# A change to a kernel

A Trainium2 kernel in raw Bass. Each change is traced through the code before it is run; then its result is given, and at the end why.

## The inputs

From the reference program:

~~~python
D_MODEL = 1024
BATCH = 1
SEQ = 256
DEPTH = 2
GRID_W = 64
CTX_LEN = 256
HEAD_DIM = 64
ATTN_SCALE = HEAD_DIM ** -0.5
BLOCK = 128
N_MIX_HEADS = D_MODEL // HEAD_DIM
A_HEADS = N_MIX_HEADS // 2
A_KV_HEADS = A_HEADS // 4
A_WINDOW = 128
B_HEADS = N_MIX_HEADS - A_HEADS
NA_KH_MAX = 8
NA_KW = 16
NA_QCOLS = 16
NA_KCOLS = 32
C_HEADS = D_MODEL // (2 * HEAD_DIM)
C_VDIM = 2 * HEAD_DIM
ROPE_THETA = 10000.0
ROPE_AXIS_DIM = HEAD_DIM // 2
FF_DIM = 256 * math.ceil(8 * D_MODEL / (3 * 256))
N_EXPERTS = 8
TOP_K = 2
EXPERT_FF = 7 * D_MODEL // 2
LN_EPS = 1e-5
N_EVEN = (DEPTH + 1) // 2
N_ODD = DEPTH // 2
DN_ALPHA = (2 * DEPTH) ** 0.25
DN_BETA = (8 * DEPTH) ** -0.25
MASK_VALUE = -1e30
A_Q = A_HEADS * HEAD_DIM
A_KV = A_KV_HEADS * HEAD_DIM
B_W = B_HEADS * HEAD_DIM
AB_SPLITS = [A_Q, A_Q + A_KV, A_Q + 2 * A_KV, A_Q + 2 * A_KV + B_W, A_Q + 2 * A_KV + 2 * B_W]
AB_IN = A_Q + 2 * A_KV + 3 * B_W
AB_OUT = A_Q + B_W
C_QK = C_HEADS * 2 * HEAD_DIM
~~~

The reference program's inputs, by name, type and shape:

~~~text
x: float32 [1, 256, 1024]
c: float32 [1, 1024]
ctx: float32 [1, 256, 1024]
c_ctx: float32 [1024]
w_mod: float32 [2, 1024, 6144]
b_mod: float32 [2, 6144]
ln_g: float32 [2, 2, 1024]
ln_b: float32 [2, 2, 1024]
w_in_ab: float32 [1, 1024, 2304]
w_out_ab: float32 [1, 1024, 1024]
sink_a: float32 [1, 8]
rpb_b: float32 [1, 8, 15, 31]
w_in_c: float32 [1, 1024, 3072]
w_out_c: float32 [1, 1024, 1024]
lam_c: float32 [1, 4, 64]
subln_c: float32 [1, 128]
w_ffn_up: float32 [1, 1024, 5632]
w_ffn_down: float32 [1, 2816, 1024]
w_router: float32 [1, 1024, 8]
w_exp_up: float32 [1, 8, 1024, 7168]
w_exp_down: float32 [1, 8, 3584, 1024]
~~~

## The kernel

This version passes the check below. Parts that the changes do not touch are left out, as marked.

~~~python
import math
from contextlib import ExitStack
import numpy as np
import concourse.bass as bass
from concourse import mybir
F32 = mybir.dt.float32
F32R = mybir.dt.float32r
U32 = mybir.dt.uint32
I32 = mybir.dt.int32
ALU = mybir.AluOpType
ACT = mybir.ActivationFunctionType
AX = mybir.AxisListType
P = 128
D = 1024
KT = D // P
SEQ = 256
CTX = 256
BLK = 4
TOK = BLK * P
DEPTH = 2
HD = 64
# ... lines 22 to 26 left out
C_HEADS = 8
# ... lines 28 to 33 left out
EFF = 3584
EFT = EFF // P
EPS = 1e-5
ALPHA = (2 * DEPTH) ** 0.25
SCALE = HD ** -0.5
MASK = -1e30 / SCALE
LAM_INIT = 0.8 - 0.6 * math.exp(-0.3)
CW = 2048
NB_MOD = 6 * D // 512
N_MOD = NB_MOD * 2
MOD_ATT, MOD_GAP = 8, 2
# ... lines 45 to 50 left out
C_ID, C_ROT, C_MA, C_MB, C_COS, C_SIN, C_IOTA, C_ADD = 0, 128, 256, 768, 832, 1088, 1344, 1352
# ... lines 52 to 74 left out
    half = HD // 2
# ... lines 76 to 95 left out
def trunk(nc, x, ctx_in, vecs, consts, item_consts, w_mod, ln_g, ln_b, w_in_ab, w_out_ab, sink_a, rpb, w_in_c,
          w_out_c, lam_c, subln, w_up, w_down, w_router, w_eup, w_edown, out):
    ctx = ExitStack()
    with ctx:
        base = 16512
        def sb(name, shape, dt, off):
            return nc.alloc_sbuf_tensor_at(name, shape, dt, offset=base + off)
        def sem(name):
            return ctx.enter_context(nc.semaphore(name))
        K = 1024
        X = sb("X", [P, BLK, D], F32, 0)
        HH = sb("HH", [P, KT, TOK], F32R, 16 * K)
        HL = sb("HL", [P, KT, TOK], F32R, 32 * K)
# ... lines 109 to 112 left out
        CN = sb("CN", [P, C_ALL], F32, 112 * K)
# ... lines 114 to 116 left out
        VT = sb("VT", [P, 112], F32, o); o += 448
        ST = sb("ST", [P, KT, 2], F32, o); o += 64
        STS = sb("STS", [P, KT, 4], F32R, o); o += 128
# ... lines 120 to 126 stand in the diff
        assert o <= R0, o
        F = sb("F", [P, KT, TOK], F32, R0)
        QT = sb("QT", [P, 8, TOK], F32, R0)
        KTT = sb("KTT", [P, 8, TOK], F32, R0 + 16 * K)
# ... lines 131 to 140 stand in the diff
        GH = sb("GH", [P, 2, 2, TOK], F32R, R0 + 44 * K)
        GL = sb("GL", [P, 2, 2, TOK], F32R, R0 + 52 * K)
        T = sb("T", [P, 2, 512], F32, R0 + 60 * K)
        GATE = sb("GATE", [P, 2, D], F32, R0 + 64 * K)
        LNR = sb("LNR", [P, 2, D], F32, R0 + 72 * K)
# ... lines 146 to 165 left out
        MX = lambda g: SM[:, (g % 2) * 8:(g % 2) * 8 + 8]
        MM = lambda g: SM[:, 16 + (g % 2) * 4:20 + (g % 2) * 4]
        NM = lambda g: SM[:, 24 + (g % 2) * 4:28 + (g % 2) * 4]
        SU = lambda g: SM[:, 32 + (g % 2) * 4:36 + (g % 2) * 4]
        SD = lambda g: SM[:, 40 + (g % 2) * 4:44 + (g % 2) * 4]
        SE = lambda g: SM[:, 48 + (g % 2) * 4:52 + (g % 2) * 4]
# ... lines 172 to 179 stand in the diff
        SQ = SM[:, 156:160]
        RS = SM[:, 160:164]
        NMR = SM[:, 164:168]
        LG = SM[:, 176:184]
# ... lines 184 to 194 left out
        PS = ctx.enter_context(nc.psum_tensor("PS", [P, 8, 512], F32))
        fbias = nc.dram_tensor("bias_rows", [B_HEADS * DR, GRID_W, ZL], F32, kind="Internal").ap()
        ident = CN[:, C_ID:C_ID + P]
# ... lines 198 to 205 left out
        for n0 in (0, 256, 512, 768, 1024, 1280, 1536):
# ... lines 207 to 255 left out
        s_small = sem("small_inputs_landed")
# ... lines 257 to 272 left out
        s_modc = sem("mod_columns_ready")
        s_zero = sem("zero_tile_ready")
# ... lines 275 to 282 left out
        s_qdr = sem("projection_copied")
        s_rps = sem("rotated_in_psum")
        s_rope = sem("rope_done")
        s_sc = sem("scores_in_psum")
        s_scd = sem("scores_copied")
        s_nm = sem("negative_max_ready")
        s_sink = sem("sink_exp_done")
        s_exp = sem("exp_done")
        s_cmb = sem("difference_ready")
        s_ptp = sem("probs_transposed")
        s_ptc = sem("probs_transposed_copied")
        s_ops = sem("attention_in_psum")
        s_osb = sem("attention_copied")
        s_ob = sem("attention_block_ready")
# ... lines 297 to 302 stand in the diff
        s_gate = sem("gate_rows_ready")
        s_lnr = sem("norm_rows_landed")
# ... lines 305 to 351 left out
        groups = [[(b, g) for b in range(4) for g in range(4)], [(b, g) for b in (2, 3) for g in range(4)]]
        NG0 = len(groups[0])
        assert 2 * MOD_ATT == NG0 and MOD_ATT + 2 * MOD_GAP == NB_MOD
        g_base = [0, NG0]
        pt_base = [0, 4 * NG0]
        NPT = 4 * NG0 + 2 * len(groups[1])
        def n_keys(l, b):
            return CTX if l == 0 and b < 2 else TOK
# ... lines 360 to 365 stand in the diff
        y_read = [0, 8, 16, 20]
        y_before = [0, 8, 8, 12]
        NT0 = 4 + 1 + 4 + 4 + 4 + 4
        NT1 = 8 + 8 + 8
        def head_of(l, g, j):
            if l == 1:
                return 2 * g + j // 2, j % 2, 2 * g + j // 2
            if g < 2:
                h = 4 * g + j
# ... lines 375 to 382 stand in the diff
            if g < 2:
                return V0[:, :, g * HD:(g + 1) * HD]
            h = 4 * (g - 2) + j
            return V0[:, :, P + h * HD:P + (h + 1) * HD]
# ... lines 387 to 396 left out
        N_ROPE0, N_ROPE = 6, 6 + 16
# ... lines 398 to 466 left out
        def _(sp):
# ... lines 468 to 491 left out
            with sp.Fori(0, n_items) as i:
                e = sp.value_load(TAB[0:1, bass.ds(i + 24, 1)], min_val=0, max_val=NE - 1)
                for q, (what, st, half) in enumerate(order):
# ... lines 495 to 498 left out
                    else:
                        n0 = st * 512 + (EFF if what == "u" else 0)
# ... lines 501 to 503 left out
            for b in (2, 3):
                sp.wait_ge(s_ln, ln_before[3] + b - 1)
                sp.dma_start(out[0, (b - 2) * P:(b - 1) * P, :], X[:, b, :]).then_inc(s_out, 16)
            sp.wait_ge(s_out, 32)
        @block.gpsimd
        def _(gp):
            gp.memset(ZP[:, :], 0.0).then_inc(s_zp, 1)
            gp.memset(ZERO[:, :], 0.0).then_inc(s_zero, 1)
            for b in range(2):
                gp.dma_start(X[:, b, :], ctx_in[0, b * P:(b + 1) * P, :]).then_inc(s_x, 16)
# ... lines 514 to 520 stand in the diff
                             rpb[0, h, KH_MAX - ROWS:KH_MAX - ROWS + DR]).then_inc(s_zpl, 16)
            gp.wait_ge(s_zpl, 16 * B_HEADS)
            gp.wait_ge(s_modused, N_MOD)
            rows = ZP[:, 0:ZL]
            gp.dma_start(fbias, rows.unsqueeze(1).to_broadcast([B_HEADS * DR, GRID_W, ZL])).then_inc(s_fb, 16)
            gp.wait_ge(s_fb, 16)
            fb = fbias.rearrange("(h r) c z -> r h (c z)", h=B_HEADS)
            for r in range(ROWS):
                for kr in range(ROWS):
                    src = fb[kr - r + ROWS - 1][:, GRID_W - 1:GRID_W - 1 + GRID_W * (ZL - 1)]
                    src = src.rearrange("h (c y) -> c h y", y=ZL - 1)[:, :, 0:GRID_W]
                    p0 = (r % 2) * GRID_W
                    gp.dma_start(BIAS[p0:p0 + GRID_W, r // 2, :, kr * GRID_W:(kr + 1) * GRID_W], src)\
# ... lines 534 to 540 stand in the diff
                gp.dma_start(LNR[:, 1, :], ln_b[p // 2, p % 2].partition_broadcast(P)).then_inc(s_lnr, 16)
                if p == 2:
                    gp.dma_start(CM[:, :], item_consts).then_inc(s_cm, 16)
                    gp.dma_start(WR[:, :, :], w_router[0].rearrange("(k p) e -> p k e", p=P)).then_inc(s_wr, 16)
        @block.tensor
        def _(pe):
            mm = nc.tensor.matmul
# ... lines 548 to 553 left out
            def mod_columns(n, bank):
                pe.wait_ge(s_modrow, n + 1)
                for j in range(4):
                    at = (n % NB_MOD * 4 + j) * 2
                    row, add = (mod_row(n, 4), CN[0:4, C_ADD:C_ADD + 2]) if n < NB_MOD else \
                        (mod_row(n), CN[0:2, C_ID:C_ID + 2])
                    last = mm(PS[:, bank, at:at + 2], row[:, j, :], add, start=True, stop=True)
                return last
# ... lines 562 to 630 left out
            def project(l):
# ... lines 632 to 676 left out
                for nh in range(1 if l == 0 else 2):
                    for b in range(BLK):
                        if t[0] + b - t0 >= PB:
                            pe.wait_ge(s_qdr, t[0] + b - PB + 1)
                    for kh in range(2):
# ... lines 682 to 689 left out
                                last.then_inc(s_qps, 1)
                        if kh == 0:
# ... lines 692 to 754 stand in the diff
                                                       OSB[:, (half * 4 + j) * P:(half * 4 + j + 1) * P], ident)
                    last.then_inc(s_otp, 1)
                def mod_between(i):
                    if i % 2 == 0 and i >= 2:
                        if i >= 4:
                            pe.wait_ge(s_otr, i // 4)
# ... lines 761 to 783 stand in the diff
                        pe.wait_ge(s_gate, 4 if l == 0 else 10)
                        if l == 0:
                            pe.wait_ge(s_modc, 1 + MOD_ATT)
# ... lines 787 to 874 left out
            def turn(i, st):
                pe.wait_ge(s_mrd, i * NST + (st + 2))
                if st == 0:
                    pe.wait_ge(s_myd, i * 4 + 4)
                else:
                    pe.wait_ge(s_at, i * NST + st)
                for j in range(4):
                    last = nc.tensor.transpose(PS[:, 6, j * P:(j + 1) * P], AF[:, st % 2, j * P:(j + 1) * P],
                                               ident)
                last.then_inc(s_tp, 1)
            def experts():
# ... lines 886 to 944 left out
                pe.wait_ge(s_gev, n_items * 2 + 2)
                pe.wait_ge(s_gtc, n_items)
# ... lines 947 to 953 stand in the diff
            ffn()
# ... lines 955 to 961 stand in the diff
            experts()
        @block.scalar
        def _(act):
            fn = nc.scalar.activation
            done = [0]
            def split(upto):
                for c in range(done[0], min(upto, C_MOE)):
# ... lines 969 to 973 left out
                    fn(WH[:, c % 2, :], raw("weight", c), ACT.Copy).then_inc(s_hi, 1)
                    done[0] = c + 1
            act.wait_ge(s_vtc, 1)
            for s in range(2):
                fn(ST[:, :, s], VT[:, 96 + 8 * s:104 + 8 * s], ACT.Silu).then_inc(s_silu, 1)
# ... lines 979 to 995 left out
            def h_phase(h):
# ... lines 997 to 999 left out
                for dt in range(KT):
                    act.wait_ge(s_hps, 8 * h + dt + 1)
                    for s, lo in ((1, 0), (0, CTX)):
                        if h == 3 and s == 1:
                            continue
                        last = fn(F[:, dt, lo:lo + 256], PS[:, dt % 4, lo:lo + 256], ACT.Identity,
                                  bias=MODC[:, l, seg * 8 + dt, s:s + 1],
                                  scale=MODC[:, l, (seg + 1) * 8 + dt, s:s + 1])
                    last.then_inc(s_hf, 1)
            def project(l):
                t = 0 if l == 0 else NT0
                for c, tiles in projection(l):
                    split(c + 2)
                    for cols, dst in tiles:
                        act.wait_ge(s_qps, t + 1)
                        if isinstance(dst, str):
                            for kv in range(A_KV):
                                for half in range(2):
                                    last = fn(KTT[half * HD:(half + 1) * HD, kv, :],
                                              PS[kv * HD:(kv + 1) * HD, tile_bank(l, t), cols], ACT.Copy)
                            last.then_inc(s_qdr, 1)
# ... lines 1021 to 1077 stand in the diff
                    for half in range(2):
                        act.wait_ge(s_gps, n + 1)
                        fn(GATE[:, s, half * 512:(half + 1) * 512], PS[:, 4 + s * 2 + half, :], ACT.Copy)\
                            .then_inc(s_gate, 1)
                        n += 1
            def norm(p):
                n0 = NB_MOD + MOD_ATT + p * MOD_GAP
# ... lines 1085 to 1088 left out
                fn(SQ[:, 0:n], SV[:, 0:n], ACT.Sqrt).then_inc(s_std, 1)
                act.wait_ge(s_rs, p + 1)
                for i, b in enumerate(ln_blocks(p)):
                    fn(X[:, b, :], X[:, b, :], ACT.Identity, bias=NMR[:, i:i + 1], scale=RS[:, i:i + 1])\
                        .then_inc(s_xh, 1)
                if p < 2:
                    mod_row_out(n0 + 1, (n0 + 1) % 2)
# ... lines 1096 to 1102 stand in the diff
                norm(2 * l)
            split(2)
            mixer(0)
            h_phase(1)
            gates(1)
            for st in range(FT // 2):
                cg = C_UP + 2 * st
                split(cg + 2)
                for j in range(2):
# ... lines 1112 to 1114 left out
                    fn(T[:, j, :], PS[:, st % 2 * 4 + j, :], ACT.Silu).then_inc(s_silg, 1)
# ... lines 1116 to 1185 left out
        def _(dve):
# ... lines 1187 to 1191 left out
            def link(ins):
                ins.then_inc(chain_sem[0], 1)
                chain[0] += 1
                dve.wait_ge(chain_sem[0], term[0] + chain[0])
            def split(upto):
                for c in range(done[0], min(upto, C_MOE)):
                    dve.wait_ge(s_hi, c + 1)
                    v.tensor_tensor(WL[:, c % 2, :], raw("weight", c), WH[:, c % 2, :].bitcast(F32),
                                    ALU.subtract).then_inc(s_lo, 1)
# ... lines 1201 to 1207 left out
            for m in range(N_MOD):
                dve.wait_ge(s_mhi, m + 1)
                v.tensor_tensor(WL[:, m % 2, :], raw("mod", m), WH[:, m % 2, :].bitcast(F32),
                                ALU.subtract).then_inc(s_mlo, 1)
            dve.wait_ge(s_small, 48)
            lp = LAMP[:, :].rearrange("p (a b c) -> p a b c", a=2, b=2)
# ... lines 1214 to 1220 stand in the diff
                    link(v.tensor_scalar(at, at, 1.0, None, ALU.add))
            mod_batches = [0]
            def mod_columns(n0, n1, bank):
                mod_batches[0] += 1
                dve.wait_ge(s_modcol, mod_batches[0])
                l, nb = divmod(n0, NB_MOD)
                nb, ne = nb * 4, (nb + n1 - n0) * 4
                ps = PS[:, bank, nb * 2:ne * 2].rearrange("p (n s) -> p n s", s=2)
                v.tensor_tensor(MODC[:, l, nb:ne, :], ps, VT[:, l * 48 + nb:l * 48 + ne].unsqueeze(2)
                                .to_broadcast([P, ne - nb, 2]), ALU.add).then_inc(s_modc, 1)
# ... lines 1231 to 1240 left out
            def h_phase(h):
                toks = slice(0, TOK)
                for dt in range(KT):
                    dve.wait_ge(s_hf, 8 * h + dt + 1)
                    link(v.tensor_copy(HH[:, dt, toks], F[:, dt, toks]))
                    v.tensor_tensor(HL[:, dt, toks], F[:, dt, toks], HH[:, dt, toks].bitcast(F32),
                                    ALU.subtract).then_inc(s_hr, 1)
            def rope(l, i):
                cos, sin = CN[:, C_COS:C_COS + SEQ], CN[:, C_SIN:C_SIN + SEQ]
                for n, tt, j in rope_tiles(l, i):
                    t = tt[:, j, CTX:TOK]
                    dve.wait_ge(s_rps, n + 1)
                    if n >= 1:
                        dve.wait_ge(s_rope, n)
# ... lines 1255 to 1280 stand in the diff
                            add = CN[:, C_MA + (b - 2) * SEQ:C_MA + (b - 1) * SEQ] if g < 2 else \
                                BIAS[:, b - 2, 4 * (g - 2) + j, :]
                            v.tensor_tensor_reduce(out=S[:, gi % 2, j, CTX:TOK], in0=PS[:, u % 2, CTX:TOK], in1=add,
                                                   scale=SCALE, scalar=-3e38, op0=ALU.add, op1=ALU.max,
                                                   accum_out=mx[:, 2 * j:2 * j + 1])
                            v.tensor_tensor_reduce(out=S[:, gi % 2, j, 0:CTX], in0=PS[:, u % 2, 0:CTX],
                                                   in1=ZERO[:, 0:CTX], scale=SCALE, scalar=-3e38, op0=ALU.add,
                                                   op1=ALU.max, accum_out=mx[:, 2 * j + 1:2 * j + 2])\
                                .then_inc(s_scd, 1)
                        else:
                            v.tensor_tensor_reduce(out=S[:, gi % 2, j, 0:nk], in0=PS[:, u % 2, 0:nk],
                                                   in1=ZERO[:, 0:nk], scale=SCALE, scalar=-3e38, op0=ALU.add,
                                                   op1=ALU.max, accum_out=mx[:, j:j + 1]).then_inc(s_scd, 1)
                    dve.wait_ge(s_scd, 4 * gi + 4)
                    top = MX(gi)[:, 0:4]
# ... lines 1296 to 1337 stand in the diff
                    link(v.scalar_tensor_tensor(r[:, :, 1], r[:, :, 1], LAM, sums[:, :, 0], ALU.mult, ALU.mult))
                    for h in range(2):
# ... lines 1340 to 1375 stand in the diff
                for i, b in enumerate(bs):
                    half = slice(nh * 512, (nh + 1) * 512)
# ... lines 1378 to 1383 left out
                    v.scalar_tensor_tensor(X[:, b, half], X[:, b, half], ALPHA, TMP[:, :],
                                           ALU.mult, ALU.add).then_inc(s_yread, 1)
                    dve.wait_ge(s_yread, y_read[p] + nh * len(bs) + i + 1)
                    link(v.bn_stats(ST6[:, i, nh * 6:nh * 6 + 6], X[:, b, half]))
            def norm(p):
# ... lines 1389 to 1398 left out
                for i, b in enumerate(bs):
# ... lines 1400 to 1402 left out
                    v.tensor_tensor(xb, xb, LNR[:, 1, :], ALU.add).then_inc(s_ln, 1)
                if p < 2:
                    n0 = NB_MOD + MOD_ATT + p * MOD_GAP
                    mod_columns(n0, n0 + MOD_GAP, 3)
            def mixer(l):
                h_phase(2 * l)
                for i, (c, _) in enumerate(projection(l)):
                    split(c + 2)
                    if i >= 1:
                        rope(l, i - 1)
# ... lines 1413 to 1419 stand in the diff
                split(c0 + 5)
                residual(2 * l, 1)
# ... lines 1422 to 1425 left out
            for st in range(FT // 2):
                cg = C_UP + 2 * st
                split(cg + 3)
                for j in range(2):
# ... lines 1430 to 1433 left out
                    v.tensor_tensor(GT[:, 2 * st + j, :], T[:, j, :], PS[:, st % 2 * 4 + 2 + j, :],
                                    ALU.mult).then_inc(s_mul, 1)
# ... lines 1436 to 1564 left out
~~~

## The check

Each version is built for the chip and then run in the instruction-level simulator with its race detector on. The run must end, and the outputs must be finite and agree with the reference within bounds. A version can fail by a data race, a semaphore race, a deadlock, NaN or inf, wrong values, a read of memory that it has not written, or a refusal by the build. The simulator fills memory that was never written with NaN and refuses most reads of bytes that still belong to an earlier tile. The race detector takes semaphore waits and drains, with what follows from them, as order. Queue order serves between TensorE's matmuls and transposes, except in the row-tile case below; on another engine it does not order a compute instruction's write after an earlier compute instruction's read, whatever the distance. It also counts as data races, when nothing orders them, two engines on one PSUM bank and 32-partition quadrant, reads included; two matmuls from different row tiles of one tiling mode into one bank and quadrant; and two Pool instructions in which different Q7 cores both read or both write the same 16 partitions, the cores being counted from each operand's start partition. A wait on an engine's compute instruction covers its earlier compute instructions. Most reads of SBUF or PSUM bytes last written under another tensor's name are refused, padding included.

## Change 1, to the kernel above

~~~diff
--- before.py
+++ after.py
@@ -120,7 +120,7 @@
         MODC = sb("MODC", [P, DEPTH, 48, 2], F32, o); o += 768
         SINK = sb("SINK", [P, A_HEADS], F32, o); o += 32
         LAMP = sb("LAMP", [P, 4 * HD], F32, o); o += 1024
-        SUBL = sb("SUBL", [P, P], F32, o); o += 512
+        SUBC = sb("SUBC", [P, 1], F32, o); o += 32
         SM = sb("SM", [P, 512], F32, o); o += 2048
         IDX = sb("IDX", [P, 8], U32, o); o += 32
         R0 = 125 * K
@@ -131,10 +131,11 @@
         V0 = sb("V0", [P, BLK, 640], F32, R0 + 32 * K)
         BIAS = sb("BIAS", [P, 2, B_HEADS, SEQ], F32, R0 + 42 * K)
         V1 = sb("V1", [P, BLK, D], F32, R0 + 32 * K)
-        TQ = sb("TQ", [P, D], F32, R0 + 48 * K)
+        TQ = sb("TQ", [P, P], F32, R0 + 48 * K)
         S = sb("S", [P, 2, 4, 512], F32, R0 + 58 * K)
         PT = sb("PT", [P, 2, 512], F32, R0 + 74 * K)
         OSB = sb("OSB", [P, D], F32, R0 + 78 * K)
+        OSBX = sb("OSBX", [P, D], F32, R0 + 52 * K)
         VR = sb("VR", [112, P], F32, R0 + 62 * K)
         ZP = sb("ZP", [B_HEADS * DR, ZL + 1], F32, R0 + 64 * K)
         GT = sb("GT", [P, FT, TOK], F32, R0)
@@ -172,8 +173,8 @@
         RI = lambda g: SM[:, 56 + (g % 2) * 4:60 + (g % 2) * 4]
         LT = SM[:, 64:72]
         LAM = SM[:, 72:73]
-        SS = SM[:, 80:88]
-        SS2 = SM[:, 88:96]
+        SS = lambda q: SM[:, 256 + 16 * q:264 + 16 * q]
+        SR2 = lambda q: SM[:, 264 + 16 * q:272 + 16 * q]
         ST6 = SM[:, 96:144].rearrange("p (b s) -> p b s", b=4)
         MV = SM[:, 144:152].rearrange("p (b s) -> p b s", b=4)
         SV = SM[:, 152:156]
@@ -297,6 +298,7 @@
         s_otp = sem("attention_block_transposed")
         s_oth = sem("attention_hi_ready")
         s_otr = sem("attention_split")
+        s_sqa = sem("group_squares_summed")
         s_ssq = sem("square_sums_ready")
         s_ssr = sem("square_sums_rooted")
         s_gps = sem("gate_rows_in_psum")
@@ -360,6 +362,14 @@
         def pts_before(gi):
             return 4 * gi if gi <= NG0 else 4 * NG0 + 2 * (gi - NG0)
         turn_banks = (6, 5)
+        S1_BANKS = (0, 1, 7, 6)
+        NG1 = len(groups[1])
+        def turn1_bank(q, half):
+            return 6 if q == 1 and half == 1 else 5
+        def pv_cols(i, j):
+            return slice(i % 2 * 256 + j * P, i % 2 * 256 + (j + 1) * P)
+        def osb1(q):
+            return OSB if q == 0 else OSBX
         def ln_blocks(p):
             return (0, 1, 2, 3) if p < 2 else (2, 3)
         ln_before = [0, 4, 8, 10, 12]
@@ -375,8 +385,6 @@
                 return h // 2, h % 2, g
             h = 4 * (g - 2) + j
             return 4 + h // 2, h % 2, 2 + h // 2
-        def score_bank(l, u):
-            return u % 2 if l == 0 else (0, 1, 7)[u % 3]
         def values(l, g, j):
             if l == 1:
                 return V1[:, :, (2 * g + j) * P:(2 * g + j + 1) * P]
@@ -514,7 +522,7 @@
                 gp.dma_start(X[:, 2 + b, :], x[0, b * P:(b + 1) * P, :]).then_inc(s_x, 16)
             gp.dma_start(SINK[:, :], sink_a[0].partition_broadcast(P)).then_inc(s_small, 16)
             gp.dma_start(LAMP[:, :], lam_c[0].rearrange("a b -> (a b)").partition_broadcast(P)).then_inc(s_small, 16)
-            gp.dma_start(SUBL[:, :], subln[0].partition_broadcast(P)).then_inc(s_small, 16)
+            gp.dma_start(SUBC[:, :], subln[0].rearrange("(p o) -> p o", o=1)).then_inc(s_small, 16)
             gp.wait_ge(s_zp, 1)
             for h in range(B_HEADS):
                 gp.dma_start(ZP[h * DR:(h + 1) * DR, GRID_W - NKW:GRID_W - NKW + DC],
@@ -534,7 +542,7 @@
                         .then_inc(s_bl, 16)
             for p in range(4):
                 if p % 2 == 0:
-                    gp.wait_ge(s_otr, 4 if p == 0 else 6)
+                    gp.wait_ge(s_otr, 4 if p == 0 else 8)
                 else:
                     gp.wait_ge(s_ln, ln_before[p])
                 gp.dma_start(LNR[:, 0, :], ln_g[p // 2, p % 2].partition_broadcast(P)).then_inc(s_lnr, 16)
@@ -692,63 +700,51 @@
                             last.then_inc(s_khalf, 1)
                         c += 1
                     t[0] += BLK
-            def attention(l):
-                gs = groups[l]
-                pe.wait_ge(s_qdr, NT0 if l == 0 else NT0 + NT1)
-                pe.wait_ge(s_rope, N_ROPE0 if l == 0 else N_ROPE)
+            def attention0():
+                gs = groups[0]
+                pe.wait_ge(s_qdr, NT0)
+                pe.wait_ge(s_rope, N_ROPE0)
                 def scores(gi, b, g, units):
-                    nk = n_keys(l, b)
+                    nk = n_keys(0, b)
                     for j in units:
                         u = 4 * gi + j
-                        if l == 0 and u >= 2:
+                        if u >= 2:
                             pe.wait_ge(s_scd, u - 1)
-                        if l == 1 and u - 4 * g_base[l] >= 3:
-                            pe.wait_ge(s_exp, u - 2)
-                        qt, half, kt = head_of(l, g, j)
+                        qt, half, kt = head_of(0, g, j)
                         hp = slice(half * HD, half * HD + HD)
-                        mm(PS[:, score_bank(l, u), 0:nk], QT[hp, qt, b * P:(b + 1) * P], KTT[hp, kt, 0:nk],
+                        mm(PS[:, u % 2, 0:nk], QT[hp, qt, b * P:(b + 1) * P], KTT[hp, kt, 0:nk],
                            start=True, stop=True).then_inc(s_sc, 1)
                 def weigh(gi, b, g):
-                    nk = n_keys(l, b)
-                    units = 4 if l == 0 else 2
+                    nk = n_keys(0, b)
                     n0 = pts_before(gi)
                     def turn(j):
                         n = n0 + j
-                        if l == 0:
-                            pe.wait_ge(s_exp, 4 * gi + j + 1)
-                        else:
-                            pe.wait_ge(s_cmb, 2 * (gi - NG0) + j + 1)
+                        pe.wait_ge(s_exp, 4 * gi + j + 1)
                         if n >= 2:
                             pe.wait_ge(s_ptc, n - 1)
                         for kt in range(nk // P):
                             last = nc.tensor.transpose(PS[:, 2 + n % 2, kt * P:(kt + 1) * P],
-                                                       S[:, gi % 2, j if l == 0 else 2 * j, kt * P:(kt + 1) * P],
+                                                       S[:, gi % 2, j, kt * P:(kt + 1) * P],
                                                        ident)
                         last.then_inc(s_ptp, 1)
                     turn(0)
-                    for j in range(units):
-                        if j + 1 < units:
+                    for j in range(4):
+                        if j + 1 < 4:
                             turn(j + 1)
                         if j == 0 and gi >= 2:
                             pe.wait_ge(s_osb, gi - 1)
                         if j == 0 and gi % 4 == 1 and gi >= 4:
                             pe.wait_ge(s_otr, gi // 4)
                         pe.wait_ge(s_ptc, n0 + j + 1)
-                        n = HD if l == 0 else P
                         for kt in range(nk // P):
-                            last = mm(PS[:, 4 + gi % 2, j * n:(j + 1) * n], PT[:, (n0 + j) % 2, kt * P:(kt + 1) * P],
-                                      values(l, g, j)[:, kt, :], start=(kt == 0), stop=(kt == nk // P - 1))
+                            last = mm(PS[:, 4 + gi % 2, j * HD:(j + 1) * HD], PT[:, (n0 + j) % 2, kt * P:(kt + 1) * P],
+                                      values(0, g, j)[:, kt, :], start=(kt == 0), stop=(kt == nk // P - 1))
                     last.then_inc(s_ops, 1)
                 def turn_block(i):
-                    n = i + (0 if l == 0 else 4)
-                    if l == 0:
-                        pe.wait_ge(s_osb, 4 * (i + 1))
-                    else:
-                        pe.wait_ge(s_ob, i + 1)
-                    if n >= 1:
-                        pe.wait_ge(s_otr, n)
-                    if l == 0:
-                        pe.wait_ge(s_modc, 1 + 2 * i + 1)
+                    pe.wait_ge(s_osb, 4 * (i + 1))
+                    if i >= 1:
+                        pe.wait_ge(s_otr, i)
+                    pe.wait_ge(s_modc, 1 + 2 * i + 1)
                     for half in range(2):
                         for j in range(4):
                             last = nc.tensor.transpose(PS[:, turn_banks[half], j * P:(j + 1) * P],
@@ -761,23 +757,71 @@
                             pe.wait_ge(s_modc, i // 2)
                         mod_columns(NB_MOD + i // 2 - 1, 6).then_inc(s_modcol, 1)
                     mod_half(NB_MOD + i // 2, i % 2, PS[0:2, 7, :])
-                scores(g_base[l], *gs[0], range(4))
+                scores(0, *gs[0], range(4))
                 for i, (b, g) in enumerate(gs):
-                    gi = g_base[l] + i
                     if i + 1 < len(gs):
-                        scores(gi + 1, *gs[i + 1], (0, 1))
-                    if l == 0:
-                        mod_between(i)
+                        scores(i + 1, *gs[i + 1], (0, 1))
+                    mod_between(i)
                     if i + 1 < len(gs):
-                        scores(gi + 1, *gs[i + 1], (2, 3))
-                    weigh(gi, b, g)
+                        scores(i + 1, *gs[i + 1], (2, 3))
+                    weigh(i, b, g)
                     if i == NG0 - 1:
                         mod_columns(NB_MOD + i // 2, 7).then_inc(s_modcol, 1)
                     if g == 3:
                         turn_block(i // 4)
+            def attention1():
+                pe.wait_ge(s_qdr, NT0 + NT1)
+                pe.wait_ge(s_rope, N_ROPE)
+                def scores(i):
+                    gi, (b, g) = NG0 + i, groups[1][i]
+                    for j in range(4):
+                        if i >= 1:
+                            pe.wait_ge(s_exp, 4 * (gi - 1) + j + 1)
+                        qt, half, kt = head_of(1, g, j)
+                        hp = slice(half * HD, half * HD + HD)
+                        mm(PS[:, S1_BANKS[j], :], QT[hp, qt, b * P:(b + 1) * P], KTT[hp, kt, :],
+                           start=True, stop=True).then_inc(s_sc, 1)
+                def turn(i):
+                    gi = NG0 + i
+                    for j in range(2):
+                        n = pts_before(gi) + j
+                        pe.wait_ge(s_cmb, 2 * i + j + 1)
+                        pe.wait_ge(s_ptc, n - 1)
+                        for kt in range(4):
+                            last = nc.tensor.transpose(PS[:, 2 + n % 2, kt * P:(kt + 1) * P],
+                                                       S[:, gi % 2, 2 * j, kt * P:(kt + 1) * P], ident)
+                        last.then_inc(s_ptp, 1)
+                def weigh(i):
+                    gi, (b, g) = NG0 + i, groups[1][i]
+                    pe.wait_ge(s_osb, gi - 1)
+                    for j in range(2):
+                        n = pts_before(gi) + j
+                        pe.wait_ge(s_ptc, n + 1)
+                        for kt in range(4):
+                            last = mm(PS[:, 4, pv_cols(i, j)], PT[:, n % 2, kt * P:(kt + 1) * P],
+                                      values(1, g, j)[:, kt, :], start=(kt == 0), stop=(kt == 3))
+                    last.then_inc(s_ops, 1)
+                def turn_block(q):
+                    pe.wait_ge(s_ob, q + 1)
+                    for half in range(2):
+                        pe.wait_ge(s_otr, 4 + 2 * q if turn1_bank(q, half) != turn1_bank(q, 0) else 4 + 2 * q + half)
+                        for j in range(4):
+                            last = nc.tensor.transpose(PS[:, turn1_bank(q, half), j * P:(j + 1) * P],
+                                                       osb1(q)[:, (half * 4 + j) * P:(half * 4 + j + 1) * P], ident)
+                        last.then_inc(s_otp, 1)
+                scores(0)
+                scores(1)
+                for i in range(NG1):
+                    turn(i)
+                    if i + 2 < NG1:
+                        scores(i + 2)
+                    weigh(i)
+                    if i == 6:
+                        turn_block(0)
+                turn_block(1)
             def project_out(l):
                 c = C_OUT0 if l == 0 else C_OUT1
-                pe.wait_ge(s_otr, 4 if l == 0 else 6)
+                pe.wait_ge(s_otr, 4 if l == 0 else 8)
                 gates(2 * l)
                 for nh in range(2):
                     if nh == 1:
@@ -947,7 +991,7 @@
                 scatter(n_items, range(4))
             h_phase(0)
             project(0)
-            attention(0)
+            attention0()
             project_out(0)
             mod_gap(0)
             h_phase(1)
@@ -955,7 +999,7 @@
             mod_gap(1)
             h_phase(2)
             project(1)
-            attention(1)
+            attention1()
             project_out(1)
             h_phase(3)
             router()
@@ -1021,57 +1065,87 @@
                         else:
                             fn(dst, PS[:, tile_bank(l, t), cols], ACT.Copy).then_inc(s_qdr, 1)
                         t += 1
-            def attention(l):
-                gs = groups[l]
+            def attention0():
+                gs = groups[0]
                 def exps(gi, b, j):
-                    nk = n_keys(l, b)
-                    if l == 0:
-                        if j == 0:
-                            act.wait_ge(s_nm, gi + 1)
-                        fn(S[:, gi % 2, j, 0:nk], S[:, gi % 2, j, 0:nk], ACT.Exp, bias=NM(gi)[:, j:j + 1],
-                           accum_out=SU(gi)[:, j:j + 1]).then_inc(s_exp, 1)
-                    else:
-                        if j == 0 and gi - 2 >= NG0:
-                            act.wait_ge(s_ptp, pts_before(gi - 1))
-                        act.wait_ge(s_nm, NG0 + 4 * (gi - NG0) + j + 1)
-                        fn(S[:, gi % 2, j, 0:nk], PS[:, score_bank(l, 4 * gi + j), 0:nk], ACT.Exp,
-                           bias=NM(gi)[:, j:j + 1], scale=SCALE, accum_out=SU(gi)[:, j:j + 1]).then_inc(s_exp, 1)
+                    nk = n_keys(0, b)
+                    if j == 0:
+                        act.wait_ge(s_nm, gi + 1)
+                    fn(S[:, gi % 2, j, 0:nk], S[:, gi % 2, j, 0:nk], ACT.Exp, bias=NM(gi)[:, j:j + 1],
+                       accum_out=SU(gi)[:, j:j + 1]).then_inc(s_exp, 1)
                 def sinks(gi, g):
-                    if l == 0 and g < 2:
+                    if g < 2:
                         fn(SE(gi), SD(gi), ACT.Exp).then_inc(s_sink, 1)
                 for j in range(4):
-                    exps(g_base[l], gs[0][0], j)
-                sinks(g_base[l], gs[0][1])
+                    exps(0, gs[0][0], j)
+                sinks(0, gs[0][1])
                 for i, (b, g) in enumerate(gs):
-                    gi = g_base[l] + i
-                    units = 4 if l == 0 else 2
-                    if l == 1 and i + 1 < len(gs):
-                        exps(gi + 1, gs[i + 1][0], 0)
-                    if l == 0 and i % 2 == 0 and i >= 2:
+                    gi = i
+                    if i % 2 == 0 and i >= 2:
                         mod_row_out(NB_MOD + i // 2 - 1, 7)
                     for j in range(4):
-                        if j < units:
-                            n = pts_before(gi) + j
-                            act.wait_ge(s_ptp, n + 1)
-                            nk = n_keys(l, b)
-                            fn(PT[:, n % 2, 0:nk], PS[:, 2 + n % 2, 0:nk], ACT.Copy).then_inc(s_ptc, 1)
+                        n = pts_before(gi) + j
+                        act.wait_ge(s_ptp, n + 1)
+                        nk = n_keys(0, b)
+                        fn(PT[:, n % 2, 0:nk], PS[:, 2 + n % 2, 0:nk], ACT.Copy).then_inc(s_ptc, 1)
                         if i + 1 < len(gs) and j >= 1:
-                            exps(gi + 1, gs[i + 1][0], j - 1 if l == 0 else j)
-                        if i + 1 < len(gs) and l == 0 and j == 3:
+                            exps(gi + 1, gs[i + 1][0], j - 1)
+                        if i + 1 < len(gs) and j == 3:
                             exps(gi + 1, gs[i + 1][0], 3)
                     if i + 1 < len(gs):
                         sinks(gi + 1, gs[i + 1][1])
                     if i == NG0 - 1:
                         mod_row_out(NB_MOD + i // 2, 7)
                     if g == 3:
-                        if l == 1:
-                            act.wait_ge(s_ssq, i // 4 + 1)
-                            fn(SS2, SS, ACT.Sqrt).then_inc(s_ssr, 1)
-                        n = i // 4 + (0 if l == 0 else 4)
-                        act.wait_ge(s_otp, n + 1)
+                        act.wait_ge(s_otp, i // 4 + 1)
                         for half in range(2):
                             fn(HH[:, half * 4:half * 4 + 4, b * P:(b + 1) * P],
                                PS[:, turn_banks[half], :].rearrange("p (j q) -> p j q", j=4), ACT.Copy).then_inc(s_oth, 1)
+            def attention1():
+                def exps(i):
+                    gi = NG0 + i
+                    for j in range(4):
+                        act.wait_ge(s_nm, NG0 + 4 * i + j + 1)
+                        fn(S[:, gi % 2, j, :], PS[:, S1_BANKS[j], :], ACT.Exp, bias=NM(gi)[:, j:j + 1],
+                           scale=SCALE, accum_out=SU(gi)[:, j:j + 1]).then_inc(s_exp, 1)
+                def turned(i):
+                    for j in range(2):
+                        n = pts_before(NG0 + i) + j
+                        act.wait_ge(s_ptp, n + 1)
+                        fn(PT[:, n % 2, :], PS[:, 2 + n % 2, :], ACT.Copy).then_inc(s_ptc, 1)
+                def squares(i):
+                    q, g = i // 4, i % 4
+                    act.wait_ge(s_osb, NG0 + i + 1)
+                    for h in range(2):
+                        at = 2 * g + h
+                        fn(TQ[:, :], osb1(q)[:, at * P:(at + 1) * P], ACT.Square,
+                           accum_out=SS(q)[:, at:at + 1]).then_inc(s_sqa, 1)
+                        act.wait_ge(s_sqa, 2 * i + h + 1)
+                def root(q):
+                    act.wait_ge(s_ssq, q + 1)
+                    fn(SR2(q), SS(q), ACT.Sqrt).then_inc(s_ssr, 1)
+                def block_hi(q):
+                    b = 2 + q
+                    for half in range(2):
+                        act.wait_ge(s_otp, 4 + 2 * q + half + 1)
+                        fn(HH[:, half * 4:half * 4 + 4, b * P:(b + 1) * P],
+                           PS[:, turn1_bank(q, half), :].rearrange("p (j q) -> p j q", j=4), ACT.Copy,
+                           scale=SUBC[:, :]).then_inc(s_oth, 1)
+                exps(0)
+                exps(1)
+                for i in range(NG1):
+                    turned(i)
+                    if i + 2 < NG1:
+                        exps(i + 2)
+                    if i >= 1:
+                        squares(i - 1)
+                    if i == 5:
+                        root(0)
+                    if i == 6:
+                        block_hi(0)
+                squares(NG1 - 1)
+                root(1)
+                block_hi(1)
             def gates(p):
                 n = (0, 4, 8, 10)[p]
                 for s in ((0, 1) if p < 2 else (1,)):
@@ -1096,7 +1170,10 @@
             def mixer(l):
                 h_phase(2 * l)
                 project(l)
-                attention(l)
+                if l == 0:
+                    attention0()
+                else:
+                    attention1()
                 gates(2 * l)
                 c0 = C_OUT0 if l == 0 else C_OUT1
                 split(c0 + 5)
@@ -1214,7 +1291,7 @@
             prod = SM[:, 240:368].rearrange("p (a c) -> p a c", a=2)
             link(v.tensor_tensor(prod, lp[:, :, 0, :], lp[:, :, 1, :], ALU.mult))
             v.reduce_sum(LT[:, 0:2], prod, AX.X).then_inc(s_lam, 1)
-            link(v.tensor_scalar(SUBL[:, :], SUBL[:, :], 1.0 - LAM_INIT, None, ALU.mult))
+            link(v.tensor_scalar(SUBC[:, :], SUBC[:, :], 1.0 - LAM_INIT, None, ALU.mult))
             for l in range(DEPTH):
                 for seg in (1, 4):
                     at = VT[:, l * 48 + seg * 8:l * 48 + seg * 8 + 8]
@@ -1255,26 +1332,17 @@
                     link(v.tensor_tensor(OSB[:, 0:SEQ], PS[:, 6 + n % 2, 0:SEQ], sin, ALU.mult))
                     link(v.tensor_tensor(t, t, cos, ALU.mult))
                     v.tensor_tensor(t, t, OSB[:, 0:SEQ], ALU.add).then_inc(s_rope, 1)
-            def attention(l):
-                gs = groups[l]
+            def attention0():
+                gs = groups[0]
                 n_sink = [0]
-                if l == 0:
-                    dve.wait_ge(s_zero, 1)
+                dve.wait_ge(s_zero, 1)
                 def front(gi, b, g):
-                    nk = n_keys(l, b)
-                    two = l == 0 and b >= 2
-                    if l == 1:
-                        for j in range(4):
-                            u = 4 * gi + j
-                            dve.wait_ge(s_sc, u + 1)
-                            link(v.reduce_max(MX(gi)[:, j:j + 1], PS[:, score_bank(l, u), 0:nk], AX.X))
-                            v.tensor_scalar(NM(gi)[:, j:j + 1], MX(gi)[:, j:j + 1], -SCALE, None, ALU.mult)\
-                                .then_inc(s_nm, 1)
-                        return
+                    nk = n_keys(0, b)
+                    two = b >= 2
                     for j in range(4):
                         u = 4 * gi + j
                         dve.wait_ge(s_sc, u + 1)
-                        if j == 0 and gi - 2 >= g_base[l]:
+                        if j == 0 and gi >= 2:
                             dve.wait_ge(s_ptp, pts_before(gi - 1))
                         mx = MX(gi)
                         if two:
@@ -1296,42 +1364,57 @@
                     if two:
                         link(v.reduce_max(MM(gi), MX(gi).rearrange("p (j t) -> p j t", t=2), AX.X))
                         top = MM(gi)
-                    if l == 0 and g < 2:
+                    if g < 2:
                         link(v.tensor_tensor(MM(gi), top, SINK[:, 4 * g:4 * g + 4], ALU.max))
                         top = MM(gi)
                         link(v.tensor_tensor(SD(gi), SINK[:, 4 * g:4 * g + 4], top, ALU.subtract))
                     v.tensor_scalar(NM(gi), top, -1.0, None, ALU.mult).then_inc(s_nm, 1)
-                def back(i, gi, b, g):
+                def back(gi, b, g):
                     dve.wait_ge(s_exp, 4 * gi + 4)
-                    if l == 0:
-                        if g < 2:
-                            n_sink[0] += 1
-                            dve.wait_ge(s_sink, n_sink[0])
-                            link(v.tensor_tensor(SU(gi), SU(gi), SE(gi), ALU.add))
-                        link(v.reciprocal(RI(gi), SU(gi)))
-                        dve.wait_ge(s_ops, gi + 1)
-                        if g == 0 and gi >= 4:
-                            dve.wait_ge(s_otp, gi // 4)
-                        v.tensor_tensor(OSB[:, g * 256:(g + 1) * 256].rearrange("p (j d) -> p j d", j=4),
-                                        PS[:, 4 + gi % 2, 0:256].rearrange("p (j d) -> p j d", j=4),
-                                        RI(gi).unsqueeze(2).to_broadcast([P, 4, HD]), ALU.mult)\
-                            .then_inc(s_osb, 1)
-                    else:
-                        dve.wait_ge(s_ops, gi + 1)
-                        if g == 0:
-                            dve.wait_ge(s_otp, 4 + i // 4)
-                        r = RI(gi).rearrange("p (h i) -> p h i", i=2)
-                        v.tensor_tensor(OSB[:, g * 256:(g + 1) * 256].rearrange("p (h d) -> p h d", h=2),
-                                        PS[:, 4 + gi % 2, 0:256].rearrange("p (h d) -> p h d", h=2),
-                                        r[:, :, 0:1].to_broadcast([P, 2, P]), ALU.mult).then_inc(s_osb, 1)
-                        dve.wait_ge(s_osb, gi + 1)
-                        og, tq = OSB[:, g * 256:(g + 1) * 256], TQ[:, g * 256:(g + 1) * 256]
-                        link(v.tensor_tensor(tq, og, og, ALU.mult))
-                        link(v.reduce_sum(SS[:, 2 * g:2 * g + 2], tq.rearrange("p (h e) -> p h e", h=2), AX.X))
-                        og = og.rearrange("p (h e) -> p h e", h=2)
-                        link(v.tensor_tensor(og, og, SUBL[:, :].unsqueeze(1).to_broadcast([P, 2, P]), ALU.mult))
-                def combine(gi):
+                    if g < 2:
+                        n_sink[0] += 1
+                        dve.wait_ge(s_sink, n_sink[0])
+                        link(v.tensor_tensor(SU(gi), SU(gi), SE(gi), ALU.add))
+                    link(v.reciprocal(RI(gi), SU(gi)))
+                    dve.wait_ge(s_ops, gi + 1)
+                    if g == 0 and gi >= 4:
+                        dve.wait_ge(s_otp, gi // 4)
+                    v.tensor_tensor(OSB[:, g * 256:(g + 1) * 256].rearrange("p (j d) -> p j d", j=4),
+                                    PS[:, 4 + gi % 2, 0:256].rearrange("p (j d) -> p j d", j=4),
+                                    RI(gi).unsqueeze(2).to_broadcast([P, 4, HD]), ALU.mult)\
+                        .then_inc(s_osb, 1)
+                front(0, *gs[0])
+                for i, (b, g) in enumerate(gs):
+                    if i + 1 < len(gs):
+                        front(i + 1, *gs[i + 1])
+                    n = NB_MOD + (i - 3) // 2
+                    if i % 2 == 1 and i >= 3:
+                        mod_columns(n, n + 1, 6)
+                    back(i, b, g)
+                    if i == NG0 - 1:
+                        mod_columns(n + 1, n + 2, 7)
+                    if g == 3:
+                        dve.wait_ge(s_osb, i + 1)
+                        dve.wait_ge(s_oth, 2 * (i // 4) + 2)
+                        for half in range(2):
+                            dst = slice(half * 4, half * 4 + 4)
+                            last = v.tensor_tensor(HL[:, dst, b * P:(b + 1) * P],
+                                                   PS[:, turn_banks[half], :].rearrange("p (j q) -> p j q", j=4),
+                                                   HH[:, dst, b * P:(b + 1) * P].bitcast(F32), ALU.subtract)
+                        last.then_inc(s_otr, 1)
+            def attention1():
+                def front(i):
+                    gi = NG0 + i
+                    for j in range(4):
+                        dve.wait_ge(s_sc, 4 * gi + j + 1)
+                        link(v.reduce_max(MX(gi)[:, j:j + 1], PS[:, S1_BANKS[j], :], AX.X))
+                        v.tensor_scalar(NM(gi)[:, j:j + 1], MX(gi)[:, j:j + 1], -SCALE, None, ALU.mult)\
+                            .then_inc(s_nm, 1)
+                def combine(i):
+                    gi = NG0 + i
                     dve.wait_ge(s_exp, 4 * gi + 4)
+                    if i >= 2:
+                        dve.wait_ge(s_osb, gi - 1)
                     link(v.reciprocal(RI(gi), SU(gi)))
                     r = RI(gi).rearrange("p (h i) -> p h i", i=2)
                     sums = SU(gi).rearrange("p (h i) -> p h i", i=2)
@@ -1340,36 +1423,51 @@
                         p0, p1 = S[:, gi % 2, 2 * h, :], S[:, gi % 2, 2 * h + 1, :]
                         v.scalar_tensor_tensor(p0, p1, RI(gi)[:, 2 * h + 1:2 * h + 2], p0, ALU.mult, ALU.add)\
                             .then_inc(s_cmb, 1)
-                front(g_base[l], *gs[0])
-                for i, (b, g) in enumerate(gs):
-                    gi = g_base[l] + i
-                    if l == 1:
-                        combine(gi)
-                    if i + 1 < len(gs):
-                        front(gi + 1, *gs[i + 1])
-                    n = NB_MOD + (i - 3) // 2
-                    if l == 0 and i % 2 == 1 and i >= 3:
-                        mod_columns(n, n + 1, 6)
-                    back(i, gi, b, g)
-                    if i == NG0 - 1:
-                        mod_columns(n + 1, n + 2, 7)
-                    if g == 3:
-                        dve.wait_ge(s_osb, gi + 1)
-                        n = i // 4 + (0 if l == 0 else 4)
-                        if l == 1:
-                            ov = OSB[:, :].rearrange("p (h e) -> p h e", h=C_HEADS)
-                            v.tensor_scalar(SS, SS, 1.0 / P, EPS, ALU.mult, ALU.add).then_inc(s_ssq, 1)
-                            dve.wait_ge(s_ssr, i // 4 + 1)
-                            link(v.reciprocal(SS, SS2))
-                            v.tensor_tensor(ov, ov, SS.unsqueeze(2).to_broadcast([P, C_HEADS, P]), ALU.mult)\
-                                .then_inc(s_ob, 1)
-                        dve.wait_ge(s_oth, 2 * n + 2)
-                        for half in range(2):
-                            dst = slice(half * 4, half * 4 + 4)
-                            last = v.tensor_tensor(HL[:, dst, b * P:(b + 1) * P],
-                                                   PS[:, turn_banks[half], :].rearrange("p (j q) -> p j q", j=4),
-                                                   HH[:, dst, b * P:(b + 1) * P].bitcast(F32), ALU.subtract)
-                        last.then_inc(s_otr, 1)
+                def back(i):
+                    gi, g = NG0 + i, i % 4
+                    dve.wait_ge(s_ops, gi + 1)
+                    if i == 0:
+                        dve.wait_ge(s_otp, 4)
+                    r = RI(gi).rearrange("p (h i) -> p h i", i=2)
+                    v.tensor_tensor(osb1(i // 4)[:, g * 256:(g + 1) * 256].rearrange("p (h d) -> p h d", h=2),
+                                    PS[:, 4, i % 2 * 256:i % 2 * 256 + 256].rearrange("p (h d) -> p h d", h=2),
+                                    r[:, :, 0:1].to_broadcast([P, 2, P]), ALU.mult).then_inc(s_osb, 1)
+                def mean_squares(q):
+                    dve.wait_ge(s_sqa, 8 * (q + 1))
+                    v.tensor_scalar(SS(q), SS(q), 1.0 / P, EPS, ALU.mult, ALU.add).then_inc(s_ssq, 1)
+                def block_scale(q):
+                    dve.wait_ge(s_ssr, q + 1)
+                    link(v.reciprocal(SS(q), SR2(q)))
+                    ov = osb1(q)[:, :].rearrange("p (h e) -> p h e", h=C_HEADS)
+                    v.tensor_tensor(ov, ov, SS(q).unsqueeze(2).to_broadcast([P, C_HEADS, P]), ALU.mult)\
+                        .then_inc(s_ob, 1)
+                def block_lo(q):
+                    b = 2 + q
+                    for half in range(2):
+                        dve.wait_ge(s_oth, 8 + 2 * q + half + 1)
+                        dst = slice(half * 4, half * 4 + 4)
+                        v.scalar_tensor_tensor(HL[:, dst, b * P:(b + 1) * P],
+                                               PS[:, turn1_bank(q, half), :].rearrange("p (j q) -> p j q", j=4),
+                                               SUBC[:, :], HH[:, dst, b * P:(b + 1) * P].bitcast(F32),
+                                               ALU.mult, ALU.subtract).then_inc(s_otr, 1)
+                front(0)
+                front(1)
+                combine(0)
+                for i in range(NG1):
+                    if i + 1 < NG1:
+                        combine(i + 1)
+                    if i + 2 < NG1:
+                        front(i + 2)
+                    if i == 6:
+                        block_scale(0)
+                    back(i)
+                    if i == 5:
+                        mean_squares(0)
+                    if i == 6:
+                        block_lo(0)
+                mean_squares(1)
+                block_scale(1)
+                block_lo(1)
             def residual(p, nh):
                 bs = ln_blocks(p)
                 dve.wait_ge(s_gate, (4, 8, 10, 12)[p])
@@ -1413,7 +1511,10 @@
                     if l == 0 and i == 5:
                         mask_biases()
                 dve.wait_ge(s_rope, N_ROPE0 if l == 0 else N_ROPE)
-                attention(l)
+                if l == 0:
+                    attention0()
+                else:
+                    attention1()
                 c0 = C_OUT0 if l == 0 else C_OUT1
                 split(c0 + 4)
                 residual(2 * l, 0)
~~~

### Trace

1. Hunks, in order.
- SUBL [P,P] becomes SUBC [P,1], so offset `o` shrinks by 480 bytes.
- TQ shrinks to [P,P] at R0+48K. OSBX is added at R0+52K, 4 KiB.
- SS/SS2 become lambdas SS(q), SR2(q) at SM 256..287.
- Semaphore s_sqa is added.
- S1_BANKS = (0,1,7,6), turn1_bank, pv_cols and osb1 are added; score_bank goes.
- The Pool load of SUBC is a 128x1 column, and the LNR wait for p=2 goes from 6 to 8.
- PE: attention splits in two. Layer 1 puts four score banks up front, PV always in bank 4 at columns i%2*256, and turns blocks through banks 5 and 6 with one s_otp per half. project_out waits s_otr 8.
- ACT: layer 1 gets exps two groups ahead, Square sums, root, and block_hi with scale SUBC.
- DVE: SUBC is scaled; layer 1 gets front/combine/back in a deeper pipeline, then mean_squares, block_scale, block_lo. The mixers dispatch by layer.

2. Space and names. V1 covers R0+32K..48K, TQ 48K..48.5K, OSBX 52K..56K, S from 58K. All four are disjoint. BIAS (42K..58K) and GL (52K..60K) share OSBX bytes in earlier phases. Each 256-column strip of OSBX is written by `back(4..7)` before `squares` reads it, since `act.wait_ge(s_osb, NG0 + i + 1)` stands first. The old readers, PE with GL and DVE with BIAS, come before the layer 1 scores on which DVE waits. SM 256..287 lies inside `prod` (240..367), a start-up scratch; it is summed before s_lam, and ACT first writes SS(0) after s_osb 17, a later DVE increment. Closed. Bytes of SM used by left-out lines cannot be judged.

3. SUBC. The source is one value per partition, and `s_small` still receives three increments of 16, so the wait for 48 holds. `scale=SUBC[:, :]` on ACT and the pointer scalar in `scalar_tensor_tensor` are [P,1] operands, which both engines take. block_lo has one PSUM tensor input and one SBUF input, so the limit of one PSUM tensor input is kept.

4. Counts. Layer 0 leaves s_otp 4, s_oth 8, s_otr 4, s_osb 16, s_nm 16, s_exp 64, s_ptc 64. Layer 1 block_hi waits s_otp 5,6 then 7,8. block_lo waits s_oth 9,10 then 11,12. s_otr ends at 4+4 = 8, matching both waits for 8. s_sqa rises by 2 per group: `8 * (q + 1)` gives 8 and 16. The counts agree.

5. Does the pipeline deadlock? PE runs scores(0), then scores(1) behind exps of group 0. DVE runs front(0), front(1), combine(0). PE turn(0) needs s_cmb 1,2. scores(2) needs exps(1), which needs front(1). ACT turned(0), then exps(2), needs front(2), which needs scores(2), issued before weigh(0). Trip 6: block_scale(0) needs root(0) at ACT trip 5, which needs mean_squares(0) at DVE trip 5, which needs squares(3) at ACT trip 4. turn_block(0) after weigh(6) needs s_ob 1, given before back(6). Its half 1 reuses bank 5 and waits s_otr 5, which follows from block_lo half 0. On the last trip, turn_block(1) waits s_otr 6 for both halves; block_lo(0) supplies it. Everything advances.

6. RI and SU reuse. combine(i) rewrites RI of the same parity as group i-2, behind `dve.wait_ge(s_osb, gi - 1)`, which is exactly back(i-2). exps(i+2) rewrites SU behind s_nm from front(i+2), which follows combine(i)'s linked reads. For S slots, exps(i+2) follows turned(i), which waited for both transposes of group i, and those waited for s_cmb. No gap here.

7. Score banks. scores(i) overwrites bank S1_BANKS[j] after `s_exp 4*(gi-1)+j+1`, and that exp itself waited for the DVE maximum of the same bank through s_nm. Bank 6 in turn_block(1) was last used by scores(7), whose exps precede s_cmb of group 7. Banks 2 and 3 are held by `s_ptc, n - 1`. These close.

8. Bank 4. The old code alternated `PS[:, 4 + gi % 2, ...]`; the new weigh writes `PS[:, 4, pv_cols(i, j)]` for every i. back(i) reads `PS[:, 4, i % 2 * 256:i % 2 * 256 + 256]`. The columns differ between neighbours, yet the bank and all four quadrants are the same. What holds weigh(i) off until back(i-1) has read? The direct wait is `pe.wait_ge(s_osb, gi - 1)`. With i=0: 15, the read of bank 4 by layer 0's group 14; group 15 used bank 5. With i=1: gi=17, wait 16, which is layer 0's last group. back(0) raises s_osb to 17, so it is not covered.

9. Indirect order for i=1. PE before weigh(1) performs turn(1) and scores(3). turn(1) waits s_cmb 3 and 4 from combine(1), which DVE issues in trip 0 ahead of back(0). scores(3) waits exps of group 2, resting on front(2), also ahead of back(0). weigh(1) then waits s_ptc from ACT turned(1); ACT before it has done turned(0) and exps(2), while squares(0) comes only after turned(1) and exps(3). None of these passes through back(0).

10. The other direction: back(0) waits s_ops 17, raised by weigh(0), and nothing makes PE stay out of bank 4 afterwards until the DVE read ends. So the read of columns 0..255 and the matmuls into 256..511 are unordered. Trip 4 repeats it: weigh(4) waits s_osb 19, back(3) gives 20; ACT's last squares before turned(4) is squares(2), giving 19. Trip 7 waits 22, while back(6) gives 23; `block_scale(0)` also stands before back(6). The Trainium skill's PSUM page says that TensorE writes and VectorE reads on one bank and quadrant collide even at disjoint columns.

11. Does `start=True` spoil finished data as well? It clears only written bits over the bank; the earlier half is complete by then, so its data stay. The numbers alone would survive; the bank conflict is the fault.

12. Remaining: the LNR load over S, PT and OSB waits s_otr 8, which follows the last turn through s_oth and s_otp, so OSB, S and PT are already read. `osb1(0)` is not rewritten in layer 1.

13. Weighing. No build refusal or deadlock appears in the printed lines. The missing order between back(i-1) and weigh(i) recurs from i=1 to 7 and depends on no data. The forecast is a PSUM bank conflict on bank 4 between TensorE's PV matmuls and DVE's read, first at weigh(1) against back(0).

Verdict before the run: it fails with a data race (chance of passing: 5 in 100).

### Result

The version failed with a data race.

~~~text
PsumBankConflict: PSUM bank conflict (core 0): PE WRITE(PS) and the earlier DVE READ(PS) both use PSUM bank 4, partitions 0-31, and nothing orders them: the earlier instruction is DVE instruction #645 and engine PE is only synchronized with DVE instructions through #644.
Prior Instruction I-9008 : DVE TensorTensor wait:S[attention_block_transposed]>=4 out=[dt.float32@OSB_76_set:[[1024, 128], [1, 256]]] in=[dt.float32@PS_set+2048:[[4096, 128], [1, 256]], dt.float32@SM_65_set+56:[[512, 128], [2, 2], [0, 128]]] op=AluOpType.mult  update:S[attention_copied]++1
Current Instruction I-5278 :  PE Matmult wait:S[probs_transposed_copied]>=67 out=[dt.float32@PS_set+2304:[[4096, 128], [1, 128]]] in=[dt.float32@V1_72_set+256:[[4096, 128], [1, 128]], dt.float32@PT_75_set:[[1024, 128], [1, 128]]] start_tensor_calc=True stop_tensor_calc=False tile_size=(128, 128) tile_position=(0, 0) 
~~~

## Trying a fix

Steps 8 to 10 found it: in layer 1's `weigh(1)`, the matmul behind `s_ptc` 67 writes PS+2304 while `back(0)`, DVE #645, reads PS+2048, both in bank 4. `wait_ge(s_osb, 16)` stops short of that read; the wait has to count 17, which is `gi`.

~~~diff
--- before.py
+++ after.py
@@ -794,5 +794,5 @@
                 def weigh(i):
                     gi, (b, g) = NG0 + i, groups[1][i]
-                    pe.wait_ge(s_osb, gi - 1)
+                    pe.wait_ge(s_osb, gi)
                     for j in range(2):
                         n = pts_before(gi) + j
~~~

Every `weigh(i)` now starts after `back(i-1)` has read bank 4; `weigh(0)` waits for layer 0's sixteenth `s_osb`. No cycle appears: before `back(i-1)` DVE needs `combine(i)` and `front(i+1)`, whose scores PE issues one trip earlier. `block_scale(0)` stands before `back(6)` but rests on group 3's squares, and `turn_block(0)` precedes `weigh(7)`. A second fault, perhaps in left-out users of SM or of OSBX's bytes, is the remaining risk. Chance of passing: 85 in 100.

The patched version passed the check.

The pass confirms the wait; the patched version was not run on a chip. `weigh(i)` waits for 16 + i, the count that `back(i-1)` makes, so the bank 4 conflict is cured in every trip. Given up is the overlap of `weigh(i)` with `back(i-1)` in trips 1 to 5; elsewhere that order already stood. The column halves stay but no longer buy concurrency.

## Why change 1 failed

The rule that decides the case is in the check and on the Trainium skill's PSUM page: two engines must be kept apart by bank and 32-partition quadrant, whatever the columns.

Before the change `PS[:, 4 + gi % 2, ...]` protected these lines. A bank came back only two groups later, and `gi - 1` = 15 + i is exactly the count that `back(i-2)` makes. The change kept that wait but brought the bank back in the next group.

A chip is exposed too: by the PSUM page, an overlap raises PSUM_COLLISION and mostly returns wrong read data. Whether the two overlap in time is not run.

The trace in hindsight. Steps 8 and 9 and the first pair of step 10 decided it, and they hold.

Step 10 is false where it counts trip 7 as another repeat: "Trip 7 waits 22, while back(6) gives 23". The numbers hold, but before `weigh(7)` PE runs `turn_block(0)`, whose half 1 waits `s_otr` 5 from `block_lo(0)`, issued after `back(6)`. That pair is ordered.

Step 13 is false: "recurs from i=1 to 7". `weigh(6)` is ordered as well: its `s_ptc` comes from `turned(6)`, after `root(0)` waited for `mean_squares(0)`, issued after `back(5)`. The unordered trips are 1 to 5.

Step 12 is false in saying that `osb1(0)` is not rewritten in layer 1: `block_scale(0)` scales it in place. That write is ordered, since it waits `s_ssr` 1, which `root(0)` raises after the squares of block 0, and `turn_block(0)` waits `s_ob` 1.

Step 2 left unseen SM uses open; the patched version passed with the same SM layout.

To carry over. When a change replaces alternating PSUM banks by column halves of one bank, recount the wait before each matmul: a wait sized for reuse two groups back leaves the previous group's read of that bank unordered. Follow indirect waits on every trip before saying how often the gap recurs.
